# A change to a kernel

A Trainium2 kernel in raw Bass. Each change is traced through the code before it is run; then its result is given, and at the end why.

## The inputs

From the reference program:

~~~python
D_MODEL = 1024
BATCH = 1
SEQ = 512
DEPTH = 1
W_A = 512
A_GROUPS = 8
A_CONV = 3
W_B = 1024
LRU_HEADS = 8
LRU_HEAD_DIM = W_B // LRU_HEADS
B_CONV = 4
LRU_C = 8.0
W_C = 512
POOL_WINDOWS = (2, 4, 8, 16)
POOL_GROUPS = len(POOL_WINDOWS)
POOL_GROUP_DIM = W_C // POOL_GROUPS
N_BRANCH = 3
SPLITS = [W_A, 2 * W_A, 3 * W_A, 3 * W_A + W_B, 3 * W_A + 2 * W_B,
          3 * W_A + 2 * W_B + W_C, 3 * W_A + 2 * W_B + W_C + D_MODEL,
          3 * W_A + 2 * W_B + W_C + 2 * D_MODEL]
IN_COLS = 3 * W_A + 2 * W_B + W_C + N_BRANCH * D_MODEL
N_GROUPS = 4
EXPERTS_PER_GROUP = 4
N_EXPERTS = N_GROUPS * EXPERTS_PER_GROUP
TOP_K = 2
D_EXPERT = 512
EPS = 1e-6
kernel_name = "hybrid_conv_lru_pool_hmoe"
_drawn_inputs = setup_inputs
def setup_inputs(seed: int = 0) -> dict:
    key = jax.random.key(seed)
    ks = jax.random.split(key, 32)
    def nrm(k, shape, scale):
        return jax.random.normal(k, shape, jnp.float32) * scale
    L, D = DEPTH, D_MODEL
    u = jax.random.uniform(ks[12], (L, W_B), jnp.float32, minval=0.9, maxval=0.999)
    sig = u ** (1.0 / LRU_C)
    lam = jnp.log(sig) - jnp.log1p(-sig)
    return {
        "x": nrm(ks[0], (BATCH, SEQ, D), 1.0),
        "norm1_g": 1.0 + nrm(ks[1], (L, D), 0.02),
        "w_in": nrm(ks[2], (L, D, IN_COLS), D ** -0.5),
        "conv_a_w": nrm(ks[3], (L, A_CONV, W_A), A_CONV ** -0.5),
        "w_a_out": nrm(ks[4], (L, W_A, D), W_A ** -0.5),
        "conv_b_w": nrm(ks[5], (L, B_CONV, W_B), B_CONV ** -0.5),
        "conv_b_b": nrm(ks[6], (L, W_B), 0.01),
        "lru_wa": nrm(ks[7], (L, LRU_HEADS, LRU_HEAD_DIM, LRU_HEAD_DIM), LRU_HEAD_DIM ** -0.5),
        "lru_ba": nrm(ks[8], (L, LRU_HEADS, LRU_HEAD_DIM), 0.01),
        "lru_wx": nrm(ks[9], (L, LRU_HEADS, LRU_HEAD_DIM, LRU_HEAD_DIM), LRU_HEAD_DIM ** -0.5),
        "lru_bx": nrm(ks[10], (L, LRU_HEADS, LRU_HEAD_DIM), 0.01),
        "lru_lambda": lam,
        "w_b_out": nrm(ks[11], (L, W_B, D), W_B ** -0.5),
        "pool_w": nrm(ks[13], (L, POOL_GROUPS, POOL_GROUP_DIM, POOL_GROUP_DIM), POOL_GROUP_DIM ** -0.5),
        "pool_scale": 1.0 + nrm(ks[14], (L, W_C), 0.02),
        "w_c_out": nrm(ks[15], (L, W_C, D), W_C ** -0.5),
        "w_o": nrm(ks[16], (L, D, D), D ** -0.5),
        "norm2_g": 1.0 + nrm(ks[17], (L, D), 0.02),
        "router_grp_w": nrm(ks[18], (L, D, N_GROUPS), D ** -0.5),
        "router_grp_b": nrm(ks[19], (L, N_GROUPS), 0.01),
        "router_exp_w": nrm(ks[20], (L, D, N_EXPERTS), D ** -0.5),
        "router_exp_b": nrm(ks[21], (L, N_EXPERTS), 0.01),
        "moe_w1": nrm(ks[22], (L, N_EXPERTS, D, D_EXPERT), D ** -0.5),
        "moe_w3": nrm(ks[23], (L, N_EXPERTS, D, D_EXPERT), D ** -0.5),
        "moe_w2": nrm(ks[24], (L, N_EXPERTS, D_EXPERT, D), D_EXPERT ** -0.5),
        "final_g": 1.0 + nrm(ks[25], (D,), 0.02),
    }
def setup_inputs(seed=0):
    import zlib
    import numpy as np
    out = dict(_drawn_inputs(seed))
    spreads = {}
    factors = {'lru_ba': 64.0,
     'lru_bx': 64.0,
     'pool_scale': 10.815,
     'router_grp_b': 19.173,
     'router_exp_b': 35.441,
     'final_g': 7.87,
     'conv_b_b': 4.33,
     'norm2_g': 3.691}
    for name, (base, spread) in spreads.items():
        noise = np.random.default_rng([zlib.crc32(name.encode()), seed]).standard_normal(out[name].shape)
        drawn = base * np.exp(spread * noise) if base else spread * noise
        out[name] = __import__('jax').numpy.asarray(drawn.astype(out[name].dtype))
    for name, factor in factors.items():
        out[name] = (out[name] * factor).astype(out[name].dtype)
    return out
~~~

## The kernel

This version passes the check below. Parts that the changes do not touch are left out, as marked.

~~~python
from contextlib import ExitStack
import concourse.bass as bass
from concourse import mybir
P = 128
SEQ, D = 512, 1024
TT = SEQ // P
KD = D // P
NE, NG, EPG = 16, 4, 4
DE = 512
N = 512
RAW_SLOTS = 6
SUB_SLOTS = 4
EXTRAS = 7
SLOTS = (NE + EXTRAS) * P
WINDOWS = (2, 4, 8, 16)
BIG = 1.0e30
EPS = 1e-6
F32, F32R = mybir.dt.float32, mybir.dt.float32r
F16, I32, U32 = mybir.dt.float16, mybir.dt.int32, mybir.dt.uint32
ALU = mybir.AluOpType
ACT = mybir.ActivationFunctionType
AX_X = mybir.AxisListType.X
MUL, ADD, SUB = ALU.mult, ALU.add, ALU.subtract
JOBS = [
# ... lines 25 to 31 left out
NJ = len(JOBS)
TITLES = []
# ... lines 34 to 36 left out
JOB = {t: i for i, t in enumerate(TITLES)}
SUBS, CHUNK_OF_JOB = [], []
# ... lines 39 to 44 left out
MIX_CHUNKS, MIX_SUBS = _c, len(SUBS)
SUBS_BEFORE = [sum(1 for s in SUBS if s[0] < j) for j in range(NJ + 1)]
assert MIX_SUBS == SUBS_BEFORE[NJ]
ROWS = {}
# ... lines 49 to 53 left out
NROWS = _r
def trunk(nc, x, norm1_g, w_in, conv_a_w, w_a_out, conv_b_w, conv_b_b, lru_wa, lru_ba, lru_wx,
# ... lines 56 to 59 left out
    def chunks_of(w):
        return w.rearrange("(c k p) (m n) -> c m p k n", p=P, k=4, n=N)
# ... lines 62 to 65 left out
    y_dram = nc.dram_tensor("expert_rows", (SLOTS, D), F32, kind="Internal").ap()
    y_blocks = y_dram.rearrange("(b p) d -> b p d", p=P)
    with ExitStack() as ctx:
        def sb(name, shape, dt=F32):
            return ctx.enter_context(nc.sbuf_tensor(name, shape, dt))
        def sem(name):
            return ctx.enter_context(nc.semaphore(name))
        ps = ctx.enter_context(nc.psum_tensor("ps", [P, 8, N], F32))
# ... lines 74 to 118 left out
        y_out = flat["tc"][:, 0:D]
        y_last = flat["td"][:, 0:D]
# ... lines 121 to 125 left out
        hid_t_hi, hid_t_lo = h_hi[:, 0:4, 2 * P:3 * P], h_lo[:, 0:4, 2 * P:3 * P]
# ... lines 127 to 133 left out
        def s(name):
            if name not in named:
                named[name] = sem(name)
            return named[name]
# ... lines 138 to 141 left out
        def act_reads(j):
            return sum(reader[k] in ("act", "both") for k, _, _ in JOBS[:j + 1])
        def dve_reads(j):
            return sum(reader[k] in ("dve", "both") for k, _, _ in JOBS[:j + 1])
        def wait_job(engine, j):
            kind, arg, _ = JOBS[j]
            if kind[:5] == "lru_r":
                engine.wait_ge(s("lru_r_done"), arg + 1)
            else:
                engine.wait_ge(sub_used, SUBS_BEFORE[j + 1])
        def half_bank(h):
            return ps[:, 4 + 2 * h:6 + 2 * h, :].rearrange("p a (k s) -> p (a k) s", s=2 * P)
        def half_of(tokens, h):
            return tokens[:, 4 * h:4 * h + 4, 0:2 * P]
        def gate_of(g):
            return tb if g == 5 else sg
        def bank(j, q):
            return 4 * (j % 2) + q
        def col(name, i):
            r = ROWS[name] + i
            return cols[:, r:r + 1]
        def mix_sub(i):
            j, c, half, _ = SUBS[i]
            t = raw[:, c % RAW_SLOTS, 2 * half:2 * half + 2, :]
            if JOBS[j][0] == "pool":
                return raw[:, c % RAW_SLOTS, 0:1, :], 1
            return t, 2
        ROW_PARAMS = (("conv_b_w", conv_b_w, 32), ("norm1_g", norm1_g, 8), ("conv_a_w", conv_a_w, 12),
                      ("pool_scale", pool_scale, 4), ("conv_b_b", conv_b_b, 8), ("lru_ba", lru_ba, 8),
                      ("lru_bx", lru_bx, 8), ("lru_lambda", lru_lambda, 8))
        def load_rows(engine, params, arrived):
            for name, w, k in params:
                src = w if len(w.shape) == 2 else w.rearrange("l a c -> l (a c)")
                engine.dma_start(rows[ROWS[name]:ROWS[name] + k, :],
                                 src.rearrange("l (r c) -> (l r) c", c=P)).then_inc(s(arrived), 16)
        block = ctx.enter_context(nc.Block())
        def body_base(e):
            return (MIX_CHUNKS, MIX_SUBS, 0) if isinstance(e, int) and e == 0 else (MIX_CHUNKS + 4, MIX_SUBS + 8, e - 1)
        XTRA_BASE = (MIX_CHUNKS + 6 * NE, MIX_SUBS + 12 * NE)
        @block.sync
        def _(sp):
            def load(c0, turn, dst, src, subs_before):
                slot = c0 % RAW_SLOTS
                if subs_before is not None:
                    sp.wait_ge(lo_made, subs_before)
                sp.dma_start(dst, src).then_inc(raw_in[slot], 16)
            def chunk_end(c):
                if c < MIX_CHUNKS:
                    return sum(1 for q in SUBS if q[1] <= c)
                return MIX_SUBS + 2 * (c - MIX_CHUNKS + 1)
            for t in range(TT):
                sp.dma_start(m_rows[:, t, :], x_rows[t]).then_inc(s(f"x_in{t}"), 16)
            for j, (kind, arg, n) in enumerate(JOBS):
                for i in range((n + 1) // 2):
                    c = CHUNK_OF_JOB[j] + i
                    slot = c % RAW_SLOTS
                    free = chunk_end(c - RAW_SLOTS) if c >= RAW_SLOTS else None
                    if c == 1:
                        sp.wait_ge(s("rows_in"), 4 * 16)
                        sp.wait_ge(s("more_rows_in"), 4 * 16)
                    dst = raw[:, slot, :, :]
                    if kind in ("lru_r0", "lru_r1"):
                        h = slice(4 * arg, 4 * arg + 4)
                        if free is not None:
                            sp.wait_ge(lo_made, free)
                        for a, w in enumerate((lru_wa, lru_wx)):
                            sp.dma_start(raw[:, slot, a, :].rearrange("p (h j) -> p h j", j=P),
                                         w[0, h].rearrange("h i j -> i h j")).then_inc(s(f"lru_in{arg}"), 16)
                        sp.sem_inc(raw_in[slot], 16)
                        continue
                    if kind == "pool":
                        if free is not None:
                            sp.wait_ge(lo_made, free)
                        sp.dma_start(raw[:, slot, 0, :].rearrange("p (h j) -> p h j", j=P),
                                     pool_w[0].rearrange("h i j -> i h j")).then_inc(raw_in[slot], 16)
                        continue
                    if kind in ("a_out", "b_out", "c_out"):
                        src = {"a_out": w_a_c, "b_out": w_b_c, "c_out": w_c_c}[kind][i, arg]
                    elif kind == "w_o":
                        src = w_o_c[i, arg]
                    else:
                        src = w_in_c[i, arg // N]
                    load(c, 0, dst, src, free)
            def expert_chunk(c0, turn, src):
                load(c0, turn, raw[:, c0 % RAW_SLOTS, :, :], src,
                     12 * turn + chunk_end(c0 - RAW_SLOTS))
            for i, w in enumerate((w1_c, w1_c, w3_c, w3_c)):
                expert_chunk(MIX_CHUNKS + i, 0, w[0, i % 2])
            def body(e, last=False):
                c0 = MIX_CHUNKS + 4
                turn = e - 1
                if not last:
                    for i, w in enumerate((w1_c, w1_c, w3_c, w3_c)):
                        expert_chunk(c0 + i, turn, w[e, i % 2])
                for i in range(2):
                    expert_chunk(c0 + (i if last else 4 + i), turn, w2_c[e - 1, i])
            with sp.Fori(1, NE) as e:
                body(e)
            body(NE, last=True)
            sp.wait_ge(s("extras_known"), 1)
            n_extra = sp.value_load(xtra_i[0:1, 8:9], min_val=0, max_val=EXTRAS)
            with sp.If(n_extra > 0):
                with sp.Fori(0, EXTRAS) as j:
                    with sp.If(n_extra > j):
                        e = sp.value_load(xtra_i[0:1, bass.ds(j, 1)], min_val=0, max_val=NE - 1)
                        c0 = XTRA_BASE[0]
                        for i, w in enumerate((w1_c, w1_c, w3_c, w3_c, w2_c, w2_c)):
                            expert_chunk(c0 + i, j, w[e, i % 2])
            for t in range(TT):
                sp.wait_ge(s("final_rows"), t + 1)
                sp.dma_start(out_rows[t], y_got[t][0]).then_inc(s(f"stored{t}"), 16)
            for t in range(TT):
                sp.wait_ge(s(f"stored{t}"), 16)
        @block.gpsimd
        def _(pool):
# ... lines 257 to 295 left out
            pool.wait_ge(s("gated"), 24)
            pool.dma_start(norm2_row, norm2_g.partition_broadcast(P)).then_inc(s("norm_rows"), 16)
            pool.dma_start(final_row, final_g.rearrange("(l d) -> l d", l=1).partition_broadcast(P)).then_inc(s("norm_rows"), 16)
            pool.wait_ge(s("m_split"), 2)
            pool.dma_start(m_rows, x_rows.rearrange("t p d -> p t d")).then_inc(s("x_again"), 16)
            def carry_waits(n):
                if not (isinstance(n, int) and n == 0):
                    pool.wait_ge(s("ticks"), n)
                nc.gpsimd.tensor_tensor(tick[:, :], ones16[:, 0:1], ones16[:, 0:1], MUL).then_inc(s("ticks"), 1)
            def store(b, tick_no, rows_of=None):
                pool.wait_ge(s("y_left"), b + 1)
                pool.wait_ge(s("y_right"), b + 1)
                carry_waits(tick_no)
                pool.dma_start(y_blocks[b], y_out if rows_of is None else rows_of).then_inc(s("y_stored"), 16)
            store(0, 0)
            with pool.Fori(1, NE - 1) as e:
                store(e, e)
            def fetch(k, source):
                for t in range(TT):
                    nc.gpsimd.indirect_dma_start(out=y_got[t][k], out_offset=None, in_=source,
                                                 in_offset=bass.IndirectOffsetOnAxis(ap=pos_i[:, k, t:t + 1], axis=0)
                                                 ).then_inc(s(f"y_got{t}{k}"), 16)
            pool.wait_ge(s("extras_known"), 1)
            n_extra = pool.value_load(xtra_i[0:1, 8:9], min_val=0, max_val=EXTRAS)
            with pool.If(n_extra < 1):
                pool.wait_ge(lo_made, MIX_SUBS + 12 * NE)
                pool.wait_ge(s("y_stored"), 16 * (NE - 1))
                fetch(0, y_dram[0:(NE - 1) * P, :])
            store(NE - 1, NE - 1, y_last)
            pool.wait_ge(s("y_stored"), 16 * NE)
            with pool.If(n_extra > 0):
                with pool.Fori(0, EXTRAS) as j:
                    with pool.If(n_extra > j):
                        store(NE + j, NE + j)
                        pool.wait_ge(s("y_stored"), 16 * (NE + 1 + j))
                fetch(0, y_dram[:, :])
            fetch(1, y_dram[:, :])
        @block.scalar
        def _(act):
            made = [0]
            def hi_sub(dst_slot, src, cols_n):
                nc.scalar.activation(w_hi[:, dst_slot, 0:cols_n, :], src, ACT.Copy).then_inc(hi_made, 1)
            def split_next():
                i = made[0]
                j, c, half, _ = SUBS[i]
                if JOBS[j][0].startswith("lru"):
                    act.wait_ge(s(f"lru_in{JOBS[j][1]}"), 32)
                act.wait_ge(raw_in[c % RAW_SLOTS], 16 * (c // RAW_SLOTS + 1))
                if i >= SUB_SLOTS:
                    act.wait_ge(sub_used, i - SUB_SLOTS + 1)
                t, n = mix_sub(i)
                hi_sub(i % SUB_SLOTS, t, n)
                made[0] += 1
            def split_to(j):
                while made[0] < SUBS_BEFORE[min(j + 1, NJ)]:
                    split_next()
            def more(j):
                if made[0] < SUBS_BEFORE[min(j + 3, NJ)]:
                    split_next()
            def moe_hi(i0, turn, c0, k):
                c = c0 + k // 2
                act.wait_ge(raw_in[c % RAW_SLOTS], 16 * (turn + c // RAW_SLOTS + 1))
                act.wait_ge(sub_used, 12 * turn + (i0 + k - SUB_SLOTS + 1))
                hi_sub((i0 + k) % SUB_SLOTS, raw[:, c % RAW_SLOTS, 2 * (k % 2):2 * (k % 2) + 2, :], 2)
            act.wait_ge(s("eps_made"), 1)
            nc.scalar.activation(stat[:, 5, 0:1], eps_col[:, :], ACT.Sqrt).then_inc(s("table_in"), 1)
# ... lines 362 to 382 left out
            def hi_of(src, name_in, name_out, y0, src_wait=None):
                for q in range(4):
                    act.wait_ge(s(name_in), q + 1)
                    nc.scalar.activation(y_hi[:, y0 + q, :], src[:, q, :], ACT.Copy).then_inc(s(name_out), 1)
            for j, (kind, arg, n) in enumerate(JOBS):
                title = TITLES[j]
                split_to(j + 1)
                if kind == "a_c":
                    wait_job(act, j)
                    for q in range(4):
                        ins = nc.scalar.activation(tb[:, q, :], ps[:, bank(j, q), :], ACT.Copy).then_inc(s("a_c"), 1)
                    act.wait_ge(s("a_c"), 4)
                    act.sem_inc(act_read, 1)
                elif kind == "a_b":
                    hi_of(ta, "y_a", "y_a_hi", 0)
                elif kind == "c_u":
                    wait_job(act, j)
                    act.wait_ge(s("a_u"), 4)
                    for q in range(4):
                        nc.scalar.activation(tb[:, q, :], ps[:, bank(j, q), :], ACT.Copy).then_inc(s("c_u"), 1)
                    act.wait_ge(s("c_u"), 4)
                    act.sem_inc(act_read, 1)
# ... lines 405 to 484 left out
                elif kind == "b_out":
                    wait_job(act, JOB["gate5"])
                    for q in range(4):
                        act.wait_ge(s("m_sum"), 4 * arg + q + 1)
                        nc.scalar.activation(h_hi[:, 4 * arg + q, :], mt[:, 4 * arg + q, :], ACT.Copy).then_inc(s("m_hi"), 1)
            def root_of(t):
                act.wait_ge(s("x_mid"), t + 1)
                if t:
                    act.wait_ge(s("sq2"), t)
                nc.scalar.activation(flat["ta"][:, 0:D], m_rows[:, t, :], ACT.Square,
                                     accum_out=stat[:, 0, t:t + 1]).then_inc(s("sq2"), 1)
                act.wait_ge(s("ms2"), t + 1)
                nc.scalar.activation(stat[:, 2, t:t + 1], stat[:, 1, t:t + 1], ACT.Sqrt).then_inc(s("root2"), 1)
            def copy_h2_t(t):
                act.wait_ge(s("h2_turned"), t + 1)
                if t >= 2:
                    act.wait_ge(s("logits"), t - 1)
                b0 = bank(JOB["w_o0"], 2 * (t % 2))
                nc.scalar.activation(h2_t[t % 2].rearrange("p k s -> p (k s)"),
                                     ps[:, b0:b0 + 2, :].rearrange("p a b -> p (a b)"), ACT.Copy).then_inc(s("h2_t"), 1)
            def h2_hi(t):
                act.wait_ge(s("h2"), t + 1)
                nc.scalar.activation(rows_hi[:, t, :], h2_nat[t % 2], ACT.Copy).then_inc(s("h2_hi"), 1)
            c0, i0 = MIX_CHUNKS, MIX_SUBS
            root_of(0)
            root_of(1)
# ... lines 511 to 520 left out
            for k in range(4):
                moe_hi(i0, 0, c0, k)
            act.wait_ge(s("soft_in"), 1)
            nc.scalar.activation(rt[:, 14, :, 0:NG], rt[:, 13, :, 0:NG], ACT.Exp).then_inc(s("soft_exp"), 1)
            nc.scalar.activation(r1[:, 6, :], r1[:, 5, :], ACT.Exp).then_inc(s("soft_exp"), 1)
            def sel_hi(n, h, used=None):
                act.wait_ge(s("sel_got"), n + 1)
                if used is not None:
                    act.wait_ge(sub_used, used)
                nc.scalar.activation(half_of(h_hi, h), half_bank(h), ACT.Copy).then_inc(s("sel_hi"), 1)
            def silu_of(b, i, turn, first=False):
                act.wait_ge(sub_used, 12 * turn + (i + 4))
                if not first:
                    act.wait_ge(s("hid"), b)
                nc.scalar.activation(silu, ps[:, 0, :], ACT.Silu).then_inc(s("silu"), 1)
            def hid_hi(b):
                act.wait_ge(s("hid_turned"), b + 1)
                nc.scalar.activation(hid_t_hi, ps[:, 1, :].rearrange("p (k s) -> p k s", s=P),
                                     ACT.Copy).then_inc(s("hid_hi"), 1)
            def y_half(b, subs, turn, first=False):
                act.wait_ge(sub_used, 12 * turn + subs)
                if not first:
                    act.wait_ge(s("y_stored"), 16 * b)
                nc.scalar.activation(y_out[:, 0:N], ps[:, 2, :], ACT.Copy).then_inc(s("y_left"), 1)
            sel_hi(0, 0)
            sel_hi(1, 1)
            for k in range(4, 8):
                moe_hi(i0, 0, c0, k)
            silu_of(0, i0, 0, first=True)
            c1, i1 = MIX_CHUNKS + 4, MIX_SUBS + 8
            for k in range(4):
                moe_hi(i1, 0, c1, k)
            def body(e, odd, more_to_come=True, first=False, last=False):
                turn = e - 1
                hid_hi(e - 1)
                for k in range(4, 8):
                    moe_hi(i1, turn, c1, k)
                silu_of(e, i1, turn)
                for k in range(8, 12):
                    moe_hi(i1, turn, c1, k)
                for k in range(4):
                    if more_to_come and odd and k == 0:
                        sel_hi(e + 1, 0, 12 * turn + (i1 + 8))
                    elif more_to_come and odd and k == 1:
                        sel_hi(e + 2, 1)
                    if last and k == 3:
                        hid_hi(e)
                    moe_hi(i1, e, c1, k)
                y_half(e - 1, i1 + 12, turn, first)
            body(1, True, first=True)
            with act.Fori(2, NE - 2, 2) as e:
                body(e, False)
                body(e + 1, True)
            body(NE - 2, False)
            body(NE - 1, True, more_to_come=False, last=True)
            act.wait_ge(sub_used, 12 * (NE - 1) + (i1 + 4))
            for half, name in enumerate(("y_left", "y_right")):
                nc.scalar.activation(y_last[:, half * N:(half + 1) * N], ps[:, 2 + half, :], ACT.Copy).then_inc(s(name), 1)
            act.wait_ge(s("extras_known"), 1)
            n_extra = act.value_load(xtra_i[0:1, 8:9], min_val=0, max_val=EXTRAS)
            with act.If(n_extra > 0):
                with act.Fori(0, EXTRAS) as j:
                    with act.If(n_extra > j):
                        b = NE + j
                        cx, ix = XTRA_BASE
                        sel_hi(NE + 2 * j, 0)
                        sel_hi(NE + 2 * j + 1, 1)
                        for k in range(8):
                            moe_hi(ix, j, cx, k)
                        silu_of(b, ix, j)
                        for k in range(8, 12):
                            moe_hi(ix, j, cx, k)
                        hid_hi(b)
                        y_half(b, ix + 12, j)
            act.wait_ge(s("table_in"), 1)
            nc.scalar.activation(stat[:, 5, 0:1], eps_col[:, :], ACT.Sqrt).then_inc(s("table_in"), 1)
            for t in range(TT):
                act.wait_ge(s("merged"), t + 1)
                if t:
                    act.wait_ge(s("sq3"), t)
                nc.scalar.activation(flat["tb"][:, 0:D], m_rows[:, t, :], ACT.Square,
                                     accum_out=stat[:, 4, t:t + 1]).then_inc(s("sq3"), 1)
                act.wait_ge(s("sq3"), t + 1)
# ... lines 604 to 606 left out
        def _(dve):
            made = [0]
            steps = [0]
            V = nc.vector
            def link(ins):
                steps[0] += 1
                ins.then_inc(s("dve_step"), 1)
                dve.wait_ge(s("dve_step"), steps[0])
            def lo_sub(slot, src, n):
                V.tensor_tensor(w_lo[:, slot, 0:n, :], src, w_hi[:, slot, 0:n, :], SUB).then_inc(lo_made, 1)
            def split_next():
                i = made[0]
                dve.wait_ge(hi_made, i + 1)
                t, n = mix_sub(i)
                lo_sub(i % SUB_SLOTS, t, n)
                made[0] += 1
            def split_to(j):
                while made[0] < SUBS_BEFORE[min(j + 1, NJ)]:
                    split_next()
            def more(j):
                if made[0] < SUBS_BEFORE[min(j + 3, NJ)]:
                    split_next()
            def moe_lo(i0, turn, c0, k):
                dve.wait_ge(hi_made, 12 * turn + (i0 + k + 1))
                c = c0 + k // 2
                lo_sub((i0 + k) % SUB_SLOTS, raw[:, c % RAW_SLOTS, 2 * (k % 2):2 * (k % 2) + 2, :], 2)
            def square(t):
                dve.wait_ge(s(f"x_in{t}"), 16)
                V.tensor_tensor_reduce(out=flat["tb"][:, t // 2 * D:(t // 2 + 1) * D], in0=m_rows[:, t, :], in1=m_rows[:, t, :],
                                       scale=1.0, scalar=0.0, op0=MUL, op1=ADD,
                                       accum_out=stat[:, 0, t:t + 1]).then_inc(s(f"sq1_{t}"), 1)
            def scale(t):
                dve.wait_ge(s("root1"), t + 1)
                link(V.reciprocal(stat[:, 3, t:t + 1], stat[:, 2, t:t + 1]))
                V.tensor_scalar(m_rows[:, t, :], m_rows[:, t, :], stat[:, 3, t:t + 1], None, MUL).then_inc(s("x_scaled"), 1)
# ... lines 642 to 657 left out
            dve.wait_ge(s("iotas"), 10)
            for g, w in enumerate(WINDOWS):
                link(V.tensor_scalar(inv_cnt[:, g, :], inv_cnt[:, g, :], float(w), None, ALU.min))
            link(V.reciprocal(inv_cnt[:, :, :], inv_cnt[:, :, :]))
# ... lines 662 to 676 left out
            def lo_of(src, name_hi, name_out, y0):
                for q in range(4):
                    dve.wait_ge(s(name_hi), q + 1)
                    V.tensor_tensor(y_lo[:, y0 + q, :], src[:, q, :], y_hi[:, y0 + q, :], SUB).then_inc(s(name_out), 1)
            for j, (kind, arg, n) in enumerate(JOBS):
# ... lines 682 to 761 left out
                elif kind in ("b_x0", "b_x1"):
                    g = arg // N - 3
                    wait_job(dve, j)
                    for tap in (1, 2, 3):
                        for q in range(4):
# ... lines 767 to 771 left out
                            ins = V.scalar_tensor_tensor(out=ta[:, q, tap:], in0=ps[:, bank(j, q), 0:SEQ - tap],
                                                         scalar=col("conv_b_w", (3 - tap) * KD + c), in1=ta[:, q, tap:],
                                                         op0=MUL, op1=ADD)
                            ins.then_inc(s(f"x_b{g}") if tap == 3 else s(f"x_b{g}_sum"), 1)
                    dve.wait_ge(s(f"x_b{g}"), 4)
                    dve.sem_inc(dve_read, 1)
                    lo_of(ta, f"x_b{g}_hi", f"x_b{g}_lo", 4 * g)
                elif kind in ("lru_i0", "lru_i1"):
                    g = arg
                    for q in range(4):
                        dve.wait_ge(s(f"i{g}"), q + 1)
                        V.tensor_tensor(tc[:, q, :], tc[:, q, :], ta[:, q, :], MUL).then_inc(s(f"ix{g}"), 1)
                    more(j)
                    for q in range(4):
                        dve.wait_ge(s(f"t{g}"), q + 1)
                        dve.wait_ge(s(f"ix{g}"), q + 1)
                        link(V.tensor_scalar(ta[:, q, :], td[:, q, :], 1.0, None, ADD))
                        link(V.reciprocal(ta[:, q, :], ta[:, q, :]))
# ... lines 790 to 812 left out
            def h2_lo(t):
                dve.wait_ge(s("h2_hi"), t + 1)
                V.tensor_tensor(rows_lo[:, t, :], h2_nat[t % 2], rows_hi[:, t, :], SUB).then_inc(s("h2_lo"), 1)
# ... lines 816 to 846 left out
            def wide(v, n):
                return v.unsqueeze(2).to_broadcast([P, TT, n])
# ... lines 849 to 873 left out
            def slots(b, halves):
                if halves is not None:
                    dve.wait_ge(s("sel_got"), halves)
                V.tensor_tensor(one_hot.rearrange("p t (c s) -> p t c s", s=P),
                                slot_iota[:, :].unsqueeze(1).unsqueeze(1).to_broadcast([P, TT, 2, P]),
                                slot_tab[:, bass.ds(b, 2), :].rearrange("p c t -> p t c").unsqueeze(3).to_broadcast([P, TT, 2, P]),
                                ALU.is_equal).then_inc(s("slots"), 1)
            slots(0, None)
            link(V.tensor_scalar(cnt[:, 1, :], count, float(P), None, ALU.is_gt))
            for k in range(2, 4):
                moe_lo(i0, 0, c0, k)
            for k in (2, 3):
                link(V.scalar_tensor_tensor(out=cnt[:, 1, :], in0=count, scalar=float(k * P), in1=cnt[:, 1, :],
# ... lines 887 to 899 left out
            def sel_lo(n, h):
                dve.wait_ge(s("sel_hi"), n + 1)
                V.tensor_tensor(half_of(h_lo, h), half_bank(h), half_of(h_hi, h), SUB).then_inc(s("sel_lo"), 1)
            def hid_of(b, i, turn, first=False):
                dve.wait_ge(sub_used, 12 * turn + (i + 8))
                dve.wait_ge(s("silu"), b + 1)
                if not first:
                    dve.wait_ge(s("hid_turned"), b)
                V.tensor_tensor(hid, ps[:, 1, :], silu, MUL).then_inc(s("hid"), 1)
            def hid_lo(b):
                dve.wait_ge(s("hid_hi"), b + 1)
                V.tensor_tensor(hid_t_lo, ps[:, 1, :].rearrange("p (k s) -> p k s", s=P), hid_t_hi, SUB).then_inc(s("hid_lo"), 1)
            def y_half(b, subs, turn, first=False):
                dve.wait_ge(sub_used, 12 * turn + subs)
                if not first:
                    dve.wait_ge(s("y_stored"), 16 * b)
                V.tensor_copy(y_out[:, N:D], ps[:, 3, :]).then_inc(s("y_right"), 1)
            link(V.tensor_tensor(pos_two[:, 0, :], pos_rel[:, 0, :], pos_rel[:, 1, :], ALU.min))
            link(V.tensor_tensor(pos_two[:, 1, :], pos_rel[:, 0, :], pos_rel[:, 1, :], ALU.max))
            link(V.tensor_copy(pos_i[:, :, :], pos_two[:, :, :]))
            sel_lo(0, 0)
            sel_lo(1, 1)
            slots(2, 2)
            for k in range(2):
                v, w = rt[:, k, :, 0:EXTRAS + 2].rearrange("p t j -> p j t"), rt[:, 2 + k, :, 0:EXTRAS + 2].rearrange("p t j -> p j t")
# ... lines 925 to 941 left out
            for row, a, b in ((2, 0, 1), (3, 1, 0)):
                link(V.tensor_tensor(r1[:, 4, :], r1[:, 9, :], r1[:, a, :], MUL))
                link(V.tensor_tensor(r1[:, 5, :], r1[:, 10, :], r1[:, b, :], MUL))
                link(V.tensor_tensor(r1[:, row, :], r1[:, 4, :], r1[:, 5, :], ADD))
            c1, i1 = MIX_CHUNKS + 4, MIX_SUBS + 8
            for k in range(4, 8):
                moe_lo(i0, 0, c0, k)
            hid_of(0, i0, 0, first=True)
            for k in range(4):
                moe_lo(i1, 0, c1, k)
            def body(e, odd, more_to_come=True, first=False, last=False):
                turn = e - 1
                hid_lo(e - 1)
                for k in range(4, 8):
                    moe_lo(i1, turn, c1, k)
                if more_to_come and odd:
                    slots(e + 3, e + 3)
                for k in range(8, 12):
                    moe_lo(i1, turn, c1, k)
                hid_of(e, i1, turn)
                for k in range(4):
                    if more_to_come and odd and k < 2:
                        sel_lo(e + 1 + k, k)
                    if last and k == 3:
                        hid_lo(e)
                    moe_lo(i1, e, c1, k)
                y_half(e - 1, i1 + 12, turn, first)
            body(1, True, first=True)
            with dve.Fori(2, NE - 2, 2) as e:
                body(e, False)
                body(e + 1, True)
            body(NE - 2, False)
            body(NE - 1, True, more_to_come=False, last=True)
            def merge_first():
                for t in range(TT):
                    o = m_rows[:, t, :]
                    dve.wait_ge(s(f"y_got{t}0"), 16)
                    V.scalar_tensor_tensor(out=o, in0=y_got[t][0], scalar=r1[:, 2, t:t + 1], in1=o,
                                           op0=MUL, op1=ADD).then_inc(s("merged_first"), 1)
# ... lines 981 to 984 left out
            with dve.If(n_extra > 0):
                with dve.Fori(0, EXTRAS) as j:
                    with dve.If(n_extra > j):
                        b = NE + j
                        cx, ix = XTRA_BASE
                        sel_lo(NE + 2 * j, 0)
                        sel_lo(NE + 2 * j + 1, 1)
                        slots(b + 1, NE + 2 * j + 2)
                        for k in range(8):
                            moe_lo(ix, j, cx, k)
                        hid_of(b, ix, j)
                        for k in range(8, 12):
                            moe_lo(ix, j, cx, k)
                        hid_lo(b)
                        y_half(b, ix + 12, j)
            with dve.If(n_extra > 0):
                merge_first()
            def merge(t):
                o = m_rows[:, t, :]
                dve.wait_ge(s("merged_first"), t + 1)
                dve.wait_ge(s(f"y_got{t}1"), 16)
                V.scalar_tensor_tensor(out=o, in0=y_got[t][1], scalar=r1[:, 3, t:t + 1], in1=o,
                                       op0=MUL, op1=ADD).then_inc(s("merged"), 1)
            def final_of(t):
                dve.wait_ge(s("root3"), t + 1)
                link(V.reciprocal(stat[:, 7, t:t + 1], stat[:, 6, t:t + 1]))
                V.scalar_tensor_tensor(out=y_got[t][0], in0=m_rows[:, t, :], scalar=stat[:, 7, t:t + 1], in1=final_row,
                                       op0=MUL, op1=MUL).then_inc(s("final_rows"), 1)
# ... lines 1013 to 1018 left out
        def _(pe):
            T = nc.tensor
            def three(o, a_hi, a_lo, b_hi, b_lo, start, stop):
                T.matmul(o, a_hi, b_hi, start=start, stop=False)
                T.matmul(o, a_hi, b_lo, start=False, stop=False)
                return T.matmul(o, a_lo, b_hi, start=False, stop=stop)
            def turn_x(t, k):
                return T.transpose(ps[:, k, t * P:(t + 1) * P], m_rows[:, t, k * P:(k + 1) * P], ident[:, :])
# ... lines 1027 to 1041 left out
            def sub_ready(i):
                pe.wait_ge(lo_made, i + 1)
            def turn_h2(t):
                pe.wait_ge(s("h2"), t + 1)
                if t == 0:
                    pe.wait_ge(dve_read, dve_reads(JOB["w_o0"]))
                if t >= 2:
                    pe.wait_ge(s("h2_t"), t - 1)
                for k in range(KD):
                    ins = T.transpose(ps[:, bank(JOB["w_o0"], 2 * (t % 2) + k // 4), (k % 4) * P:(k % 4 + 1) * P],
                                      h2_nat[t % 2][:, k * P:(k + 1) * P], ident[:, :])
                ins.then_inc(s("h2_turned"), 1)
            def route(t):
                if t == 0:
                    pe.wait_ge(s("router_in"), 64)
                pe.wait_ge(s("h2_t"), t + 1)
                pe.wait_ge(s("x_mid"), t + 1)
                for k in range(KD):
                    ins = T.matmul(ps[:, bank(JOB["w_o1"], t), 0:20], h2_t[t % 2][:, k, :], w_r[:, k, :],
                                   start=(k == 0), stop=(k == KD - 1))
                ins.then_inc(s("logits"), 1)
            sub = [0]
            for j, (kind, arg, n) in enumerate(JOBS):
# ... lines 1065 to 1071 left out
                if kind in ("lru_r0", "lru_i0", "lru_r1", "lru_i1", "pool"):
# ... lines 1073 to 1083 left out
                    for q in range(4):
                        c = slice(q * P, (q + 1) * P)
                        ins = three(ps[:, bank(j, q), :], w_hi[:, slot, a, c], w_lo[:, slot, a, c],
                                    y_hi[:, y0 + q, :], y_lo[:, y0 + q, :], True, True)
                    ins.then_inc(s("lru_r_done") if kind[:5] == "lru_r" else sub_used, 1)
                    continue
                if kind == "w_o" and arg == 1:
# ... lines 1091 to 1120 left out
                elif kind == "b_out":
                    pe.wait_ge(s("y_b0_lo"), 4)
                rhs_hi, rhs_lo, y0 = (y_hi, y_lo, 4 if kind == "c_out" else 0) if "_out" in kind else (h_hi, h_lo, 0)
                for i in range(n):
                    sub_ready(sub[0])
                    if j == 0 and i > 1:
                        pe.wait_ge(s("h_lo"), 2 * i + 2)
                    if kind == "b_out" and i == 2:
                        pe.wait_ge(s("y_b1_lo"), 4)
                    if kind == "w_o":
                        pe.wait_ge(s("m_lo"), 2 * i + 2)
                    slot = sub[0] % SUB_SLOTS
                    for k in range(2):
                        kk = 2 * i + k
                        first, last = kk == 0, kk == 2 * n - 1
                        for q in range(4):
                            c = slice(q * P, (q + 1) * P)
                            if kind == "w_o":
                                ins = three(ps[:, bank(j, q), :], h_hi[:, kk, c], h_lo[:, kk, c],
                                            w_hi[:, slot, k, :], w_lo[:, slot, k, :], first, last)
                            else:
                                ins = three(ps[:, bank(j, q), :], w_hi[:, slot, k, c], w_lo[:, slot, k, c],
                                            rhs_hi[:, y0 + kk, :], rhs_lo[:, y0 + kk, :], first, last)
                    ins.then_inc(sub_used, 1)
                    sub[0] += 1
            pe.wait_ge(s("routed"), 1)
            rb = bank(JOB["w_o0"], 3)
            for t in range(TT + 1):
                o = ps[:, rb, t * NE:(t + 1) * NE]
                for u in range(min(t + 1, TT)):
                    ins = T.matmul(o, ltri[:, :] if u == t else ones16[:, :], routed16[:, u, :],
                                   start=(u == 0), stop=(u == min(t, TT - 1)))
            ins.then_inc(s("ranked"), 1)
            def gather(n, h, pairs=None, first=False):
                if pairs is not None:
                    pe.wait_ge(s("slots"), pairs)
                if isinstance(n, int) and n == 0:
                    pe.wait_ge(s("h2_lo"), TT)
                if not first:
                    pe.wait_ge(s("sel_lo"), n - 1)
                for k in range(4):
                    o = half_bank(h)[:, k, :]
                    c = slice((4 * h + k) * P, (4 * h + k + 1) * P)
                    for t in range(TT):
                        T.matmul(o, rows_hi[:, t, c], one_hot[:, t, :], start=(t == 0), stop=False)
                        ins = T.matmul(o, rows_lo[:, t, c], one_hot[:, t, :], start=False, stop=(t == TT - 1))
                ins.then_inc(s("sel_got"), 1)
            def turn_hid(b, first=False):
                pe.wait_ge(s("hid"), b + 1)
                if not first:
                    pe.wait_ge(s("hid_lo"), b)
                for k in range(4):
                    ins = T.transpose(ps[:, 1, k * P:(k + 1) * P], hid[:, k * P:(k + 1) * P], ident[:, :])
                ins.then_inc(s("hid_turned"), 1)
            def up(i0, turn, k0, o, odd, halves=None):
                at = slice(odd * P, odd * P + P)
                for i in range(4):
                    if halves is not None and i % 2 == 0:
                        pe.wait_ge(s("sel_lo"), halves - 1 + i // 2)
                    pe.wait_ge(lo_made, 12 * turn + (i0 + k0 + i + 1))
                    slot = (i0 + k0 + i) % SUB_SLOTS
                    for k in range(2):
                        kk = 2 * i + k
                        ins = three(o, h_hi[:, kk, at], h_lo[:, kk, at], w_hi[:, slot, k, :], w_lo[:, slot, k, :],
                                    kk == 0, kk == KD - 1)
                    ins.then_inc(sub_used, 1)
            def down(i0, turn, k0):
                for i in range(4):
                    pe.wait_ge(lo_made, 12 * turn + (i0 + k0 + i + 1))
                    slot = (i0 + k0 + i) % SUB_SLOTS
                    for k in range(2):
                        kk = 2 * (i % 2) + k
                        ins = three(ps[:, 2 + i // 2, :], hid_t_hi[:, kk, :], hid_t_lo[:, kk, :],
                                    w_hi[:, slot, k, :], w_lo[:, slot, k, :], kk == 0, kk == 3)
                    ins.then_inc(sub_used, 1)
            def w1_of(b, odd, halves, i0, turn, first=False):
                if not first:
                    pe.wait_ge(s("silu"), b)
                up(i0, turn, 0, ps[:, 0, :], odd, halves)
            def w3_of(b, odd, i0, turn, first=False):
                if not first:
                    pe.wait_ge(s("hid_lo"), b)
                up(i0, turn, 4, ps[:, 1, :], odd)
            def w2_of(b, i0, turn, k0, first=False):
                pe.wait_ge(s("hid_lo"), b + 1)
                if not first:
                    pe.wait_ge(s("y_left"), b)
                    pe.wait_ge(s("y_right"), b)
                down(i0, turn, k0)
            i0, i1 = MIX_SUBS, MIX_SUBS + 8
            gather(0, 0, 1, first=True)
            gather(1, 1, first=True)
            w1_of(0, False, 2, i0, 0, first=True)
            gather(2, 0, 2)
            w3_of(0, False, i0, 0, first=True)
            def body(e, odd, pair, first=False, more_to_come=True):
                turn_hid(e - 1, first)
                w1_of(e, odd, 2 * pair + 2, i1, e - 1)
                if more_to_come:
                    gather(e + 2, int(odd), None if odd else pair + 2)
                w3_of(e, odd, i1, e - 1)
                w2_of(e - 1, i1, e - 1, 8, first)
            body(1, True, 0, first=True)
            with pe.Fori(1, NE // 2 - 1) as pair:
                body(2 * pair, False, pair)
                body(2 * pair + 1, True, pair)
            body(NE - 2, False, NE // 2 - 1, more_to_come=False)
            body(NE - 1, True, NE // 2 - 1, more_to_come=False)
            turn_hid(NE - 1)
            w2_of(NE - 1, i1, NE - 1, 0)
            pe.wait_ge(s("extras_known"), 1)
            n_extra = pe.value_load(xtra_i[0:1, 8:9], min_val=0, max_val=EXTRAS)
            with pe.If(n_extra > 0):
                with pe.Fori(0, EXTRAS) as j:
                    with pe.If(n_extra > j):
                        b = NE + j
                        ix = XTRA_BASE[1]
                        gather(NE + 2 * j, 0, NE // 2 + 1 + j)
                        gather(NE + 2 * j + 1, 1)
                        w1_of(b, False, NE + 2 * j + 2, ix, j)
                        w3_of(b, False, ix, j)
                        turn_hid(b)
                        w2_of(b, ix, j, 8)
_INS = ["x", "norm1_g", "w_in", "conv_a_w", "w_a_out", "conv_b_w", "conv_b_b", "lru_wa", "lru_ba", "lru_wx",
        "lru_bx", "lru_lambda", "w_b_out", "pool_w", "pool_scale", "w_c_out", "w_o", "norm2_g", "router_grp_w",
        "router_grp_b", "router_exp_w", "router_exp_b", "moe_w1", "moe_w3", "moe_w2", "final_g"]
def kernel(**inputs):
    import numpy as _np
    import concourse.bacc as _bacc
    from concourse import mybir as _mybir
    from concourse.bass_utils import run_bass_kernel_spmd as _run
    nc = _bacc.Bacc("TRN2", target_bir_lowering=False, num_devices=1)
    arrays, args = {}, []
    for name in _INS:
        a = _np.ascontiguousarray(inputs[name])
        arrays[f"in_{name}_dram"] = a
        args.append(nc.dram_tensor(f"in_{name}_dram", a.shape, _mybir.dt.from_np(a.dtype), kind="ExternalInput").ap())
    args.append(nc.dram_tensor("out_0_dram", (1, SEQ, D), F32, kind="ExternalOutput").ap())
# ... lines 1259 to 1262 left out
~~~

## The check

Each version is built for the chip and then run in the instruction-level simulator with its race detector on. The run must end, and the outputs must be finite and agree with the reference within bounds. A version can fail by a data race, a semaphore race, a deadlock, NaN or inf, wrong values, a read of memory that it has not written, or a refusal by the build. The simulator fills memory that was never written with NaN and refuses most reads of bytes that still belong to an earlier tile.

## Change 1, to the kernel above

~~~diff
--- before.py
+++ after.py
@@ -575,7 +575,7 @@
             body(NE - 1, True, more_to_come=False, last=True)
             act.wait_ge(sub_used, 12 * (NE - 1) + (i1 + 4))
             for half, name in enumerate(("y_left", "y_right")):
-                nc.scalar.activation(y_last[:, half * N:(half + 1) * N], ps[:, 2 + half, :], ACT.Copy).then_inc(s(name), 1)
+                nc.scalar.activation(y_last[:, half * N:(half + 1) * N], ps[:, 4 + half, :], ACT.Copy).then_inc(s(name), 1)
             act.wait_ge(s("extras_known"), 1)
             n_extra = act.value_load(xtra_i[0:1, 8:9], min_val=0, max_val=EXTRAS)
             with act.If(n_extra > 0):
@@ -962,7 +962,7 @@
                 for k in range(4):
                     if more_to_come and odd and k < 2:
                         sel_lo(e + 1 + k, k)
-                    if last and k == 3:
+                    if last and k == 2:
                         hid_lo(e)
                     moe_lo(i1, e, c1, k)
                 y_half(e - 1, i1 + 12, turn, first)
@@ -1184,13 +1184,13 @@
                         ins = three(o, h_hi[:, kk, at], h_lo[:, kk, at], w_hi[:, slot, k, :], w_lo[:, slot, k, :],
                                     kk == 0, kk == KD - 1)
                     ins.then_inc(sub_used, 1)
-            def down(i0, turn, k0):
+            def down(i0, turn, k0, banks=2):
                 for i in range(4):
                     pe.wait_ge(lo_made, 12 * turn + (i0 + k0 + i + 1))
                     slot = (i0 + k0 + i) % SUB_SLOTS
                     for k in range(2):
                         kk = 2 * (i % 2) + k
-                        ins = three(ps[:, 2 + i // 2, :], hid_t_hi[:, kk, :], hid_t_lo[:, kk, :],
+                        ins = three(ps[:, banks + i // 2, :], hid_t_hi[:, kk, :], hid_t_lo[:, kk, :],
                                     w_hi[:, slot, k, :], w_lo[:, slot, k, :], kk == 0, kk == 3)
                     ins.then_inc(sub_used, 1)
             def w1_of(b, odd, halves, i0, turn, first=False):
@@ -1227,7 +1227,8 @@
             body(NE - 2, False, NE // 2 - 1, more_to_come=False)
             body(NE - 1, True, NE // 2 - 1, more_to_come=False)
             turn_hid(NE - 1)
-            w2_of(NE - 1, i1, NE - 1, 0)
+            pe.wait_ge(s("hid_lo"), NE)
+            down(i1, NE - 1, 0, banks=4)
             pe.wait_ge(s("extras_known"), 1)
             n_extra = pe.value_load(xtra_i[0:1, 8:9], min_val=0, max_val=EXTRAS)
             with pe.If(n_extra > 0):
~~~

### Trace

1. Hunks in order.
 - ACT tail: `y_last` is copied from `ps[:, 4 + half, :]` instead of banks 2 and 3. It increments `y_left`, then `y_right`.
 - DVE `body`, `last` only: `hid_lo(e)` goes before `moe_lo` k=2 instead of k=3 (`hid_hi`, `hid_lo`, `lo_made`, bank 1).
 - PE `down`: new parameter `banks=2`, used in `ps[:, banks + i // 2, :]`.
 - PE tail: `w2_of(NE - 1, ...)` becomes `wait_ge(hid_lo, NE)` plus `down(i1, NE - 1, 0, banks=4)`. The waits `y_left >= 15` and `y_right >= 15` go with it.

2. Do the new banks agree? `down` with banks=4 writes banks 4 (i=0,1) and 5 (i=2,3), 512 fp32 each. ACT reads bank 4 for half 0 and bank 5 for half 1, after `sub_used >= 12*15 + i1 + 4`, the last sub's count. Each group starts at kk=0 and stops at kk=3. The values and shapes match.

3. Are banks 4 and 5 still in use as `half_bank(0)` = banks 4:6? The last `gather` into h=0 before the tail is n=14, from body(12). ACT and DVE read it in `sel_hi(14, 0)` and `sel_lo(14, 0)`, in body(13). PE body(14) runs `w1_of` with halves=16 and waits `sel_lo >= 15`, then 16. `sel_lo` itself waits for `sel_hi`. Both reads are finished before the new matmuls; this closes.

4. Can the moved `hid_lo(15)` deadlock? DVE now waits `hid_hi >= 16` before lo sub k=2. ACT reaches `hid_hi(15)` after `moe_hi` k=2, whose wait is `sub_used >= 180 + i1 - 1`; `w2_of(14)` brings the count to i1+180. That `w2_of(14)` needs lo subs k=8..11 of turn 14, made earlier by DVE, and `y_left`/`y_right >= 14`. `turn_hid(15)` needs `hid >= 16`, already issued by `hid_of(15)`. Nothing there needs lo sub k=2 of turn 15, so there is no cycle. Overwriting `hid_t_lo` is also safe: `hid_turned` = 16 comes after `w2_of(14)`, and the Trainium skill's TensorE page states that matmuls complete in program order.

5. What did the removed waits order? For data in banks 2 and 3, nothing is now needed: expert 15 no longer overwrites expert 14's results there. Their other role concerns the counters. `y_left` is incremented only by ACT: `y_half(14)` makes 15, the tail copy 16. `y_right` has two producers: DVE `V.tensor_copy(y_out[:, N:D], ...)` for blocks 0..14, and ACT's tail copy through `enumerate(("y_left", "y_right"))`.

6. Is DVE's 15th increment of `y_right` still ordered before ACT's? DVE's end of body(15) is: lo subs k=0,1, `hid_lo(15)`, lo subs k=2,3, then `y_half(14)`, which waits `sub_used` and `y_stored >= 224` and copies bank 3. PE's last `down` waits for `hid_lo >= 16` and lo subs through k=3, all of which precede `y_half(14)` on DVE. ACT's tail waits only on `sub_used`. Its own earlier `y_half(14)` waits `y_stored >= 224` but not `y_right`. Formerly PE's `wait_ge(s("y_right"), b)` with b=15 formed the edge DVE copy -> PE -> `sub_used` -> ACT. No printed wait replaces it.

7. Who waits on that value? Pool `store(14)`, the last trip of `Fori(1, NE - 1)`, waits `y_left >= 15` and `y_right >= 15`, then DMAs `y_out` to block 14. With `y_right` at 14, ACT's tail increment can supply 15 while DVE's copy is unfinished. The same wait can be met by either of two unordered increments from different engines. The right half of `y_out` could then be stored with block 13's values, with DVE writing it during the DMA. `store(15)` needs 16 and so needs both; it is not affected. This lies on the unconditional path.

8. Extras path: `gather(16, 0)` writes banks 4 and 5 after `slots >= 9` and `sel_lo >= 15`. The count of `slots` is 2 initial plus 7 from odd e=1..13, so 9 is reached early. `sel_lo` is 16. Neither waits for ACT's tail reads of banks 4 and 5. If `n_extra > 0`, PE writes race those reads, a bank conflict too. Whether the inputs give extras is not determinable from the printed lines (the count code is left out).

9. Weighing: bank data and progress hold without extras. The `y_right` fault applies whatever `n_extra` is, and sits on a semaphore with two unordered incrementers feeding one threshold. The bank 4/5 race depends on extras and comes later. The forecast is a semaphore race on `y_right` at `store(14)`, with the data race as the second candidate.

Verdict before the run: it fails with a semaphore race (chance of passing: 5 in 100).

### Result

The version failed with a semaphore race.

~~~text
SemaphoreRace: Activation (I-1375) increments semaphore 138:y_right from 15 to 16 and is not ordered after Pool (I-344)'s wait for it >= 15, which can be met by DVE (I-2696) (incremented it to 15) and also by this update: on hardware the wait may pass after either.
~~~

## Trying a fix

Steps 6 and 7 found it: Pool's wait for 138:y_right >= 15 is `store(14)`, DVE (I-2696) makes the 15, and Activation (I-1375) is the tail copy making 16. The repair orders the latter after DVE's. Step 8's unguarded `gather` is mended too.

~~~diff
--- before.py
+++ after.py
@@ -575,4 +575,5 @@
             body(NE - 1, True, more_to_come=False, last=True)
             act.wait_ge(sub_used, 12 * (NE - 1) + (i1 + 4))
+            act.wait_ge(s("y_right"), NE - 1)
             for half, name in enumerate(("y_left", "y_right")):
                 nc.scalar.activation(y_last[:, half * N:(half + 1) * N], ps[:, 4 + half, :], ACT.Copy).then_inc(s(name), 1)
@@ -1233,4 +1234,6 @@
             n_extra = pe.value_load(xtra_i[0:1, 8:9], min_val=0, max_val=EXTRAS)
             with pe.If(n_extra > 0):
+                pe.wait_ge(s("y_left"), NE)
+                pe.wait_ge(s("y_right"), NE)
                 with pe.Fori(0, EXTRAS) as j:
                     with pe.If(n_extra > j):
~~~

ACT now increments `y_right` to 16 only after DVE's increment to 15, so `store(14)` cannot count it in DVE's place. DVE's copy does not depend on ACT's tail, so no cycle arises. The waits for 16 on PE keep `gather` off banks 4 and 5 until ACT has read them; both counts are made before any extra block. PE still starts its last `down` early. The remaining risk is a hazard resting on left-out buffer definitions, which seems small. Chance of passing: 90 in 100.

The patched version passed the check.

The run confirms that the check finds no unordered increment or other fault left; the patched version was not run on a chip. The patch cures the fault and keeps the new banks and the earlier last `down`. It gives up the overlap of ACT's tail copies with DVE's last `y_half`; a separate counter for the tail would be another cure. The PE waits were not tested alone, and whether an extra block ran is not shown.

## Why change 1 failed

The rule behind the message: a wait must not be open to a second increment that is ordered neither after the wait nor after the increments it counted. Before the change, `pe.wait_ge(s("y_right"), b)` in `w2_of(NE - 1, ...)` protected the tail.

By the code a chip can be harmed: Pool's DMA may take the right half of `y_out` with block 13's values, or while DVE writes it. How often that happens was not run.

The trace in hindsight. The forecast was right. Steps 5 to 7 decided it, and the message names the same parties.

The recounts hold: `16 * 14` = 224, `sub_used` at 180 + i1 - 1 for k = 2, `slots` at 2 + 7 = 9, and `sel_lo` at 2 + 14 = 16.

Step 8's second fault, the extra `gather` beside ACT's tail reads, follows from the code but no result shows it. The patched version closes it with waits for `NE` on `y_left` and `y_right`; by the code the second alone should do, since ACT's queue is strictly in order and its tail increments `y_right` last, but that was not run. Whether `n_extra > 0` occurs rests on left-out lines, as the step says. The patched version keeps the moved `hid_lo` and ran to its end, which agrees with step 4.

To carry over. When a change drops waits, for instance because an output has moved to other banks, check whether those waits also ordered two engines that increment one semaphore. For every wait on it, an increment that the wait does not count but that can also meet it must be ordered after the wait or after the increments that it counts.
